# A change to a kernel

A Trainium2 kernel in raw Bass. Each change is traced through the code before it is run; then its result is given, and at the end why.

## The inputs

From the reference program:

~~~python
D_MODEL = 1024
BATCH = 1
SEQ = 512
DEPTH = 2
GRID_W = 64
CTX_LEN = 256
N_MIXERS = 2
N_SSD_LAYERS = (DEPTH + N_MIXERS - 1) // N_MIXERS
N_ATTN_LAYERS = DEPTH // N_MIXERS
EPS = 1e-6
SSD_EXPAND = 2
D_INNER = SSD_EXPAND * D_MODEL
SSD_HEADDIM = 64
SSD_HEADS = D_INNER // SSD_HEADDIM
SSD_GROUPS = 8
SSD_HPG = SSD_HEADS // SSD_GROUPS
D_STATE = 128
CONV_W = 5
SSD_CHUNK = 128
CONV_DIM = D_INNER + 2 * SSD_GROUPS * D_STATE
SSD_IN_DIM = 2 * D_INNER + 2 * SSD_GROUPS * D_STATE + 2 * SSD_HEADS
HEAD_DIM = 64
N_Q_HEADS = D_MODEL // HEAD_DIM
N_KV_HEADS = 4
Q_PER_KV = N_Q_HEADS // N_KV_HEADS
D_ATTN = N_Q_HEADS * HEAD_DIM
QKV_DIM = (N_Q_HEADS + 2 * N_KV_HEADS) * HEAD_DIM
ROPE_AXIS_DIM = HEAD_DIM // 2
ROPE_THETA = 10000.0
Q_BLOCK = 128
N_EXPERTS = 16
D_EXPERT = D_MODEL
EC_CAPACITY = 2
DEPTH_2 = 1
CHUNK = 64
N_MEM = 256
BRANCH_WIDTH = 512
N_BRANCH = 3
LRU_WIDTH = BRANCH_WIDTH
LRU_BLOCKS = 8
LRU_BLOCK = LRU_WIDTH // LRU_BLOCKS
CONV_WIDTH = 4
LRU_C = 8.0
def setup_inputs(seed=0):
    out = dict(first_inputs(seed))
    for name, value in second_inputs(seed + 1).items():
        if name != "x":
            out[name + "_2"] = value
    return out
def setup_inputs(seed=0):
    import zlib
    import numpy as np
    out = dict(_drawn_inputs(seed))
    spreads = {}
    factors = {'attn_q_norm_w': 8.0,
     'attn_k_norm_w': 8.0,
     'lru_b_a_2': 22.642,
     'lru_b_x_2': 8.0,
     'pool_scale_2': 4.909,
     'b_gate_2': 8.0,
     'g_mix_post_2': 3.454,
     'g_mem_pre_2': 4.44,
     'g_mem_kv_2': 2.959,
     'g_mem_post_2': 13.894,
     'g_ffn_pre_2': 11.422,
     'g_ffn_post_2': 22.021}
    for name, (base, spread) in spreads.items():
        noise = np.random.default_rng([zlib.crc32(name.encode()), seed]).standard_normal(out[name].shape)
        drawn = base * np.exp(spread * noise) if base else spread * noise
        out[name] = __import__('jax').numpy.asarray(drawn.astype(out[name].dtype))
    for name, factor in factors.items():
        out[name] = (out[name] * factor).astype(out[name].dtype)
    return out
~~~

## The kernel

This version passes the check below. Parts that the changes do not touch are left out, as marked.

~~~python
from contextlib import ExitStack
import numpy as np
import concourse.bass as bass
from concourse import mybir
F32 = mybir.dt.float32
F32R = mybir.dt.float32r
BF16 = mybir.dt.bfloat16
ALU = mybir.AluOpType
ACT = mybir.ActivationFunctionType
AX = mybir.AxisListType
P = 128
D = 1024
KD = D // P
LAT, CTX = 512, 256
NL, NC = LAT // P, CTX // P
NT = NL + NC
TOK = LAT + CTX
EPS = 1e-6
HALF = 512
DI = 2048
H = 32
HD = 64
# ... lines 23 to 31 left out
QH, KVH = 16, 4
# ... lines 33 to 35 left out
SLOTS = 3
# ... lines 37 to 47 left out
def flat(ap):
    return ap.rearrange("p a b -> p (a b)")
# ... lines 50 to 54 left out
        self.done = env.marks
        self.loaded = 0
        self.marks = 0
        self.blocks_p = 0
        self.ends = []
        self.hi, self.lo = env.hi, env.lo
        self.low_p, self.high_s = env.cut_sems
        self.act, self.highs = env.nc.scalar, 0
        self.limit = len(plan)
    def view(self, k, a, b):
        return self.slots[:, k % SLOTS, 0:a * b].rearrange("p (a b) -> p a b", a=a)
    def take(self, marks):
        first, before = len(self.ends), self.marks
# ... lines 68 to 72 left out
        before, blocks_before, out = self.marks, self.blocks_p, []
# ... lines 74 to 85 left out
        k, ks, cols, _ = blocks[m]
# ... lines 87 to 90 left out
        src, hi = views[k][:, ks, cols], self.part(self.hi, m, ks, cols)
# ... lines 92 to 95 left out
        k, ks, cols, _ = blocks[m]
        hi, lo = self.part(self.hi, m, ks, cols), self.part(self.lo, m, ks, cols)
# ... lines 98 to 103 left out
    def cut_after(self, act, blocks, views, m, marks):
        while m < len(blocks) and (m < CUTS or blocks[m - CUTS][3] <= marks):
            self.cut_high(act, blocks, views, m).then_inc(self.high_s, 1)
            m += 1
        return m
    def cut_rest(self, pool, blocks, views):
        for m in range(len(blocks)):
            self.highs += 1
            pool.wait_ge(self.high_s, self.highs)
            self.cut_low(pool, blocks, views, m)
    def part(self, x, m, ks, cols):
        a, b = ks.stop - ks.start, cols.stop - cols.start
        return x[:, m % CUTS, 0:a * b].rearrange("p (a b) -> p a b", a=a)
    def load_to(self, sp, end):
        while self.loaded < min(end, self.limit):
            k = self.loaded
            if k >= SLOTS:
                for sem, count in self.ends[k - SLOTS]:
                    sp.wait_ge(sem, count)
            src = self.plan[k]
            sp.dma_start(self.view(k, src.shape[1], src.shape[2]), src).then_inc(self.landed[k % SLOTS], 16)
            self.loaded += 1
# ... lines 126 to 129 left out
        self.ins, self.landed = env.ins, env.fed
# ... lines 131 to 138 left out
        src = src.rearrange("(k p) n -> p k n", p=P)
        dst = self.slots[c].rearrange("p (k n) -> p k n", k=src.shape[1])
# ... lines 141 to 147 left out
        self.env = env
        self.at = base
# ... lines 150 to 156 left out
    def sb(self, name, shape):
        size = int(np.prod(shape[1:]))
        self.at += size
        assert self.at <= AREA, (name, self.at)
        return carve(self.env, self.at - size, shape)
    def sbr(self, name, shape, dtype=F32R):
        self.at = -(-self.at // 8) * 8
        self.at += int(np.prod(shape[1:]))
        return carve_r(self.env, f"{name}_{self.env.stage}", self.at - int(np.prod(shape[1:])), shape, dtype)
    def sem(self, name):
        num = self.bank[self.n]
        self.n += 1
        return self.es.enter_context(self.env.nc.semaphore(f"{name}_{self.env.stage}", num))
# ... lines 170 to 173 left out
        def _(pool):
            pool.sem_clear(range(other[0], other[-1] + 1))
# ... lines 176 to 187 left out
def carve_r(env, name, at, shape, dtype=F32R):
# ... lines 189 to 205 left out
    nc, ins = env.nc, env.ins
# ... lines 207 to 210 left out
        loaded, masks, turned = st.sem("rows_loaded"), st.sem("masks_made"), st.sem("rows_turned")
        copied = st.sem("columns_copied")
        pieces = []
        at = 0
# ... lines 215 to 223 left out
        block = st.block()
        ps = env.ps
        @block.sync
        def _(sp):
            env.ring_.load_to(sp, 1)
            for i, s in enumerate(env.xin):
                sp.dma_start(env.x0[:, i, :], s).then_inc(env.x0_in, 16)
            env.ring_.load_to(sp, SLOTS)
# ... lines 232 to 257 left out
        def _(pe):
            pe.wait_ge(masks, 2)
            pe.wait_ge(loaded, 16 * (len(pieces) + 1))
            for t in range(tiles):
                pe.transpose(ps[:, t, 0:P], rows[:, t, :], env.ident[:]).then_inc(turned, 1)
        @block.vector
        def _(dve):
            for t in range(tiles):
                dve.wait_ge(turned, t + 1)
                dve.tensor_copy(env.cols[:, t * P:(t + 1) * P], ps[:, t, 0:P]).then_inc(copied, 1)
# ... lines 268 to 278 left out
def col(env, name, i=0):
# ... lines 280 to 282 left out
    def __init__(self, env, st, chunks, banks, keep=()):
        self.env, self.chunks, self.banks, self.keep = env, chunks, banks, keep
        self.n = len(chunks)
        self.cond, self.pick = st.sb("padded_conditions", [P, KD, 32]), st.sb("pick_rows", [P, 2])
        self.part = st.sb("partial_rows", [P, HALF])
        self.rows = st.sb("mod_rows", [2, self.n * HALF])
        self.ready, self.bias_in, self.copied = st.sem("conditions_ready"), st.sem("bias_in"), st.sem("partials_copied")
        self.summed, self.added, self.turned = st.sem("partials_summed"), st.sem("bias_added"), st.sem("mod_turned")
        self.filed, self.stored = st.sem("columns_filed"), st.sem("mod_stored")
        self.m0 = env.mods
        env.mods += self.n
    def end(self, i):
        self.env.ring_.ends.append([(self.env.mod_used, self.m0 + i + 1)])
        return len(self.env.ring_.ends) - 1
# ... lines 297 to 312 left out
        env, bank = self.env, self.banks[0]
# ... lines 314 to 324 left out
    def copy(self, act, i):
        act.wait_ge(self.env.mod_used, self.m0 + i + 1)
        if i >= 1:
            act.wait_ge(self.summed, i)
        act.activation(self.part, self.env.ps[:, self.banks[0], :], ACT.Copy).then_inc(self.copied, 1)
    def sums(self, pe, i):
        if i >= 1:
            pe.wait_ge(self.filed, i)
        pe.wait_ge(self.copied, i + 1)
        pe.matmul(self.env.ps[0:2, self.banks[1], :], self.pick, self.part, start=True, stop=True).then_inc(self.summed, 1)
    def add(self, dve, i):
        if i == 0:
            dve.wait_ge(self.bias_in, 16 * self.n)
        dve.wait_ge(self.summed, i + 1)
        s = self.place(i)
        dve.tensor_tensor(self.rows[:, s], self.env.ps[0:2, self.banks[1], :], self.rows[:, s], ALU.add).then_inc(self.added, 1)
    def turn(self, pe, i):
        pe.wait_ge(self.added, i + 1)
        for j in range(4):
            a = i * HALF + j * P
            tr = pe.transpose(self.env.ps[:, self.banks[1], 2 * j:2 * j + 2], self.rows[:, a:a + P], self.env.ident[0:2, 0:2])
        tr.then_inc(self.turned, 1)
    def file(self, dve, i):
        env, (layer, c) = self.env, self.chunks[i]
# ... lines 349 to 367 left out
    ps, ring = env.ps, env.ring_
# ... lines 369 to 372 left out
        mod = Modulate(env, st, [(0, c) for c in range(4)], (4, 5))
        whole = st.sb("features", [P, 4, HALF])
        junk = st.sb("squares", [P, D])
        ss, rstd = st.sb("mean_square", [P, NT]), st.sb("rstd", [P, NT])
        squared, eps_in, rooted, inverse = st.sem("squared"), st.sem("eps_in"), st.sem("rooted"), st.sem("rstd_ready")
        scaled, turned, out, high, low = (st.sem("rows_scaled"), st.sem("turned"), st.sem("features_out"), st.sem("high_parts"),
                                          st.sem("low_parts"))
        at = [mod.end(i) for i in range(mod.n)]
        block = st.block()
        @block.sync
        def _(sp):
            mod.start(sp)
            ring.load_to(sp, len(ring.ends) + SLOTS)
        @block.gpsimd
        def _(pool):
            mod.prepare(pool)
            for n, (o, m, u, k) in enumerate(groups):
                pool.wait_ge(out, n + 1)
                pool.tensor_copy(hh[:, k, o:o + m], whole[:, n % 4, 0:m]).then_inc(high, 1)
# ... lines 392 to 441 left out
def products(pe, out, x, y, start, stop):
    if not isinstance(x, tuple):
        return pe.matmul(out, x, y, start=start, stop=stop)
    for n, (a, b) in enumerate(((x[0], y[0]), (x[0], y[1]), (x[1], y[0]))):
        mm = pe.matmul(out, a, b, start=start and n == 0, stop=stop and n == 2)
    return mm
def norm_turn(env, base, src, hT, groups, width=D, token_out=None, load=None, keep=None, ssd=False):
    parts = isinstance(hT, tuple)
    ps, ring = env.ps, env.ring_
    nt = sum(g[1] for g in groups)
# ... lines 452 to 457 left out
            squares = st.sb("squares", [P, width])
            junk = lambda i: squares
        ss = st.sb("mean_square", [P, nt])
        rstd = st.sb("rstd", [P, nt])
        xn = token_out if token_out is not None else st.sb("scaled", [P, nt, width])
        x_in, squared, eps_in, rooted = st.sem("x_in"), st.sem("squared"), st.sem("eps_in"), st.sem("rooted")
        scaled, turned = st.sem("rows_scaled"), st.sem("turned")
# ... lines 465 to 472 left out
        block = st.block()
# ... lines 474 to 492 left out
        def _(pool):
            if ssd:
                pool.wait_ge(d_in, 16)
                for i in range(nt):
                    pool.wait_ge(xt_in[i % 2], 16 * (i // 2 + 1))
                    v = xb[:, i % 2, :].rearrange("p (h e) -> p h e", e=HD)
                    pool.tensor_tensor(v, v, dsk.unsqueeze(2).broadcast_to([P, H, HD]), ALU.mult).then_inc(dx, 1)
# ... lines 500 to 600 left out
    ps, ring, ins = env.ps, env.ring_, env.ins
# ... lines 602 to 616 left out
        conv, silu, turned, filed = st.sem("convolved"), st.sem("activated"), st.sem("turned"), st.sem("filed")
# ... lines 618 to 622 left out
        mod = Modulate(env, st, [(0, c) for c in range(4, 12)] + [(1, c) for c in range(4)], (6, 7), keep=(2, 3, 4, 5))
        first, at = len(ring.ends), []
        parts = [marked(HALF)] * nz + [marked(2 * H)] + [[(all_k, slice(f * P, (f + 1) * P), 2) for f in range(4)]] * nx
        m0, b0, blocks = ring.marks, ring.blocks_p, []
# ... lines 627 to 631 left out
        views = {k: ring.view(k, KD, 2 * H if n == nz else HALF) for n, k in enumerate(sorted({b[0] for b in blocks}))}
        closed = [(NT + 3) * (g // NT) + 3 + g % NT + 1 for g in range(NT * (nz + 1))]
        g0 = NT * (nz + 1)
        closed += [closed[-1] + n + 1 for n in range(2 * ft)]
        block = st.block()
# ... lines 637 to 724 left out
        def _(pool):
            mod.prepare(pool)
            ring.cut(pool, blocks, views)
# ... lines 728 to 785 left out
            def file(f):
                dve.wait_ge(turned, f + 1)
                b = 4
                if f >= 2:
                    dve.wait_ge(tm_out[f % 2], 16 * (f // 2))
                dve.tensor_copy(tm[:, f % 2, 0:HALF], ps[:, b, :])
                dve.tensor_copy(tm[:, f % 2, HALF:TOK], ps[:, b + 1, 0:2 * P])
                dve.drain().then_inc(filed, 1)
# ... lines 794 to 813 left out
def ssd_scan(env, t, base):
    ps = env.ps
    W = HPG * HD
    W4 = HPG * P
    with Stage(env, base) as st:
# ... lines 819 to 833 left out
        sums, sums_e, sums_v = st.sem("sums"), st.sem("sums_exp"), st.sem("sums_neg")
# ... lines 835 to 838 left out
        block = st.block()
# ... lines 840 to 938 left out
        def _(pool):
            pool.wait_ge(sums_e, 1)
            hv = lambda x: x.rearrange("p (h e) -> p h e", e=HD)
            def scale_x(m, g0, g1):
# ... lines 943 to 950 left out
                last = pool.tensor_tensor(hv(xde[:, m % 2, w]), hv(xdt[:, m % 2, w]), sp_(de), ALU.mult)
# ... lines 952 to 1008 left out
def project_add(env, base, X, hT, kd, tiles, gate=None, norm=None, load=None):
    parts = isinstance(hT, tuple)
    ps, ring = env.ps, env.ring_
# ... lines 1012 to 1017 left out
        junk = st.sb("squares", [P, D])
        ss = st.sb("mean_square", [P, n_t])
        rows_in, copied, eps_in, rooted, squared = (st.sem("rows_in"), st.sem("products_out"), st.sem("eps_in"),
                                                    st.sem("rooted"), st.sem("squared"))
        x_in = st.sem("x_in")
        marks = []
# ... lines 1024 to 1034 left out
        block = st.block()
        @block.gpsimd
        def _(pool):
            if parts:
                ring.cut_rest(pool, cuts, views)
        @block.sync
        def _(sp):
            for j, r in enumerate(rows):
                sp.dma_start(spread[:, j, :], r.partition_broadcast(P)).then_inc(rows_in, 16)
            for i, s in load or ():
                sp.dma_start(X[:, i, :], s).then_inc(x_in, 16)
            ring.load_to(sp, len(ring.ends) + SLOTS)
# ... lines 1047 to 1116 left out
def dispatch(env, layer, X, nt):
    ps = env.ps
# ... lines 1119 to 1122 left out
    with Stage(env, X_END) as st:
# ... lines 1124 to 1126 left out
        junk = st.sb("squares", [P, D])
        ss, rstd = st.sb("mean_square", [P, nt]), st.sb("rstd", [P, nt])
# ... lines 1129 to 1135 left out
        left = [st.sb(f"left_to_pick{i}", [rows, LAT]) for i in range(2)]
        val, at = st.sb("picked_values", [rows, PICK[0]]), st.sb("picked_at", [rows, PICK[0]])
        at_u = st.sb("picked_index", [rows, PICK[0]]).bitcast(mybir.dt.uint32)
        assert st.at <= FEED_AT
        w_in, squared, eps_in, rooted = st.sem("router_in"), st.sem("squared"), st.sem("eps_in"), st.sem("rooted")
# ... lines 1141 to 1144 left out
        turned, out_a, out_v = st.sem("turned"), st.sem("even_halves_out"), st.sem("odd_halves_out")
# ... lines 1146 to 1148 left out
        block = st.block()
# ... lines 1150 to 1175 left out
        def _(pool):
            pool.memset(aff, -1.0).then_inc(cleared, 1)
            pool.wait_ge(rows_in, 16 * (1 + 2 * len(segs)))
            for u in range(len(segs)):
                pool.tensor_scalar(gain[:, u, :], gain[:, u, :], 1.0, None, ALU.add)
                pool.drain()
                last = pool.tensor_tensor(gain[:, u, :], gain[:, u, :], weight, ALU.mult)
# ... lines 1183 to 1239 left out
        def _(dve):
# ... lines 1241 to 1282 left out
            for u, (o, m) in enumerate(segs):
                last = dve.tensor_tensor(aff[:, 0:m, 32 * u:32 * u + E], lg[:, o:o + m, :],
# ... lines 1285 to 1308 left out
def experts(env, layer, X, nt):
    ps, ring, feed = env.ps, env.ring_, env.feed
    segs = [(0, PICK[0], 0)] + ([(PICK[0], PICK[1], 1)] if nt > NL else [])
    S = sum(s[1] for s in segs)
# ... lines 1313 to 1325 left out
        g0, a0 = layer * 16 * (E // 2), layer * 16 * E
        turned, xgh_s, xgl_s = st.sem("gathered_turned"), st.sem("gathered_high"), st.sem("gathered_low")
        high, low_v, low_p, used = st.sem("high_parts"), st.sem("low_by_dve"), st.sem("low_by_pool"), st.sem("parts_used")
        sil, h2_s, t_s, th_s, tl_s = (st.sem("silu_done"), st.sem("hidden_done"), st.sem("hidden_turned"),
                                      st.sem("hidden_high"), st.sem("hidden_low"))
        y_s, g2_in, back = st.sem("rows_ready"), st.sem("row_gates_in"), st.sem("rows_back")
# ... lines 1332 to 1391 left out
            def products(out, x, xl, k, h, l, first, last):
                a, b = x[:, k * S:(k + 1) * S], xl[:, k * S:(k + 1) * S]
                pe.matmul(out, a, h, start=first, stop=False)
                pe.matmul(out, a, l, start=False, stop=False)
                return pe.matmul(out, b, h, start=False, stop=last)
# ... lines 1397 to 1540 left out
        def _(sp):
            ring.load_to(sp, len(ring.ends) + SLOTS)
        @block.gpsimd
        def _(pool):
            ring.cut_rest(pool, cuts, views)
# ... lines 1546 to 1580 left out
ALL_K = slice(0, KD)
def features(h, cols, tok, copies):
    return ALL_K, cols, [(lambda k, w: (w, tuple(x[:, k, tok] for x in h)), cols.stop - cols.start, tok.stop - tok.start, copies)]
def tokens(h, cols, tiles):
    groups = [((lambda k, w, t=t: (tuple(x[:, k, t * P:(t + 1) * P] for x in h), w)), P, cols.stop - cols.start, copies)
              for t, copies in tiles]
    step = min(KD, CUT // (cols.stop - cols.start))
    return [(slice(k, k + step), cols, groups) for k in range(0, KD, step)]
def tile(f):
    return slice(f * P, (f + 1) * P)
def copy_to(dst, func=ACT.Copy):
    return lambda act, s: act.activation(dst, s, func)
# ... lines 1593 to 1598 left out
        def _(pe):
            for k in range(kd):
                if k >= 8:
                    pe.wait_ge(left, k - 7)
                for t in range(nt):
                    tr = pe.transpose(ps[:, k % 8, t * P:(t + 1) * P], src[:, t, k * P:(k + 1) * P], env.ident[:])
                tr.then_inc(turned, 1)
        @block.vector
        def _(dve):
            for k in range(kd):
                dve.wait_ge(turned, k + 1)
                dve.tensor_copy(hT[:, k, :], ps[:, k % 8, 0:nt * P]).then_inc(left, 1)
        @block.sync
        def _(sp):
            env.ring_.load_to(sp, len(env.ring_.ends) + SLOTS)
# ... lines 1614 to 1627 left out
        def _(sp):
            env.ring_.load_to(sp, len(env.ring_.ends) + SLOTS)
# ... lines 1630 to 1733 left out
        def _(sp):
            env.ring_.load_to(sp, len(env.ring_.ends) + SLOTS)
# ... lines 1736 to 1828 left out
def attend_pairs(env, base, pairs, keys, scale):
# ... lines 1830 to 1832 left out
    with Stage(env, base) as st:
# ... lines 1834 to 1851 left out
        def _(sp):
            env.ring_.load_to(sp, len(env.ring_.ends) + SLOTS)
        @block.tensor
        def _(pe):
            def scores(n):
# ... lines 1857 to 1861 left out
                for r, a, b in ((0, HALF, keys), (1, 2 * keys - HALF, 2 * keys), (0, 0, HALF), (1, keys, 2 * keys - HALF)):
                    if (r, a) == (0, 0):
                        pe.wait_ge(middle, n + 1)
                    mm = pe.matmul(spot(n, a, b), qs[r][:, i], ks[r][:, a - r * keys:b - r * keys], start=True, stop=True,
                                   skip_group_check=True)
# ... lines 1867 to 1869 left out
            def turn(n):
                for t in range(2 * kt):
# ... lines 1872 to 1875 left out
                    tr = pe.transpose(spot(n, t * P, (t + 1) * P), prob[:, n % 2, t * P:(t + 1) * P], env.ident[:])
                    if t % 4 == 3:
                        tr.then_inc(turned, 1)
            def output(n):
# ... lines 1880 to 1882 left out
                for sem, count in copied(n):
# ... lines 1884 to 1886 left out
                for t in range(kt):
                    for r in range(2):
                        b = r * keys + t * P
                        pe.matmul(ps[rows[r], 6 + m % 2, a:a + P], vs[t], pT[:, n % 2, b:b + P], start=t == 0, stop=t == kt - 1,
                                  skip_group_check=True)
# ... lines 1892 to 1906 left out
        def _(act):
# ... lines 1908 to 1914 left out
            def copy_turned(n):
                for b in range(by_act(n)):
                    s = slice(b * HALF, (b + 1) * HALF)
                    act.wait_ge(turned, 3 * n + b + 1)
                    act.activation(pT[:, n % 2, s], spot(n, s.start, s.stop), ACT.Copy).then_inc(pT_a, 1)
            def leave(m):
                act.wait_ge(scaled, m + 1)
                p, a = m // 2, m % 2 * 2 * P
                act.activation(pairs[p][3][0][:, a:a + 2 * P], whole[:, m % 2, :], ACT.Copy).then_inc(high, 1)
# ... lines 1924 to 1932 left out
        def _(dve):
# ... lines 1934 to 1940 left out
            def invert(n):
                dve.wait_ge(exped, 2 * n + 2)
                dve.reciprocal(stat[:, 2 * (n % 2):2 * (n % 2) + 2, 3], stat[:, 2 * (n % 2):2 * (n % 2) + 2, 2]).then_inc(inverse, 1)
# ... lines 1944 to 1956 left out
            def leave(m):
                dve.wait_ge(high, m + 1)
                p, a = m // 2, m % 2 * 2 * P
                hi, lo = (x[:, a:a + 2 * P] for x in pairs[p][3])
                dve.tensor_tensor(lo, whole[:, m % 2, :], hi, ALU.subtract).then_inc(left, 1)
            maxima(0)
            for n in range(n_units):
                if n + 1 < n_units:
                    maxima(n + 1)
                invert(n)
                copy_turned(n)
                if n % 2 == 0 and n >= 2:
                    scale_out(n // 2 - 1)
                if n % 2 == 1 and n >= 3:
# ... lines 1971 to 1993 stand in the diff
            sp.dma_start(wk, ins["attn_k_norm_w"][0].partition_broadcast(P)).then_inc(w_in, 16)
# ... lines 1995 to 2092 stand in the diff
        ss = st.sb("mean_square", [P, nt])
        row = st.sb("weight_rows", [P, D])
        w_in, squared, eps_in, rooted = st.sem("weight_in"), st.sem("squared"), st.sem("eps_in"), st.sem("rooted")
        block = st.block()
        @block.sync
        def _(sp):
            sp.dma_start(row, weight.partition_broadcast(P)).then_inc(w_in, 16)
        @block.scalar
        def _(act):
            for t in range(nt):
                act.drain()
                act.activation(junk, X[:, t, :], ACT.Square, scale=float(D) ** -0.5, accum_out=ss[:, t:t + 1]).then_inc(squared, 1)
            act.wait_ge(eps_in, 1)
            act.activation(ss, ss, ACT.Sqrt).then_inc(rooted, 1)
        @block.vector
        def _(dve):
            dve.wait_ge(squared, nt)
            dve.tensor_scalar(ss, ss, EPS, None, ALU.add).then_inc(eps_in, 1)
            dve.wait_ge(rooted, 1)
            dve.reciprocal(ss, ss)
            dve.drain()
            dve.wait_ge(w_in, 16)
            for t in range(nt):
                dve.scalar_tensor_tensor(X[:, t, :], X[:, t, :], ss[:, t:t + 1], row, ALU.mult, ALU.mult)
PAD3, PAD15 = TAPS2 - 1, 15
class Gates:
    def __init__(self, env, st, h, chunks, banks, bufs):
# ... lines 2120 to 2123 left out
        self.ready, self.stored = st.sem("gates_ready"), [st.sem(f"gates{i}_stored") for i in range(bufs)]
# ... lines 2125 to 2134 left out
    def products(self, pe, u):
        ring = self.env.ring_
        if u >= 2:
            pe.wait_ge(self.ready, u - 1)
        pe.wait_ge(ring.low_p, self.b0 + u + 1)
        hi, lo = (ring.part(x, u, ALL_K, tile(u % 4)) for x in (ring.hi, ring.lo))
# ... lines 2141 to 2143 left out
        mm.then_inc(ring.done, 1)
    def sigmoid(self, act, u):
        dg, n = self.chunks[u // 4] // 3, self.chunks[u // 4] % 3
        act.wait_ge(self.env.ring_.done, self.m0 + u + 1)
        if u >= self.bufs:
            act.wait_ge(self.stored[u % self.bufs], 16 * (u // self.bufs))
        act.activation(self.gs[:, u % self.bufs, :], self.env.ps[:, self.banks[u % 2], :], ACT.Sigmoid,
                       bias=col(self.env, "b_gate_2", n * KD + dg * 4 + u % 4)).then_inc(self.ready, 1)
        self.highs(act, u + 1)
    def store(self, sp):
        ring = self.env.ring_
        for u in range(self.n):
            if u % 4 == 0:
                ring.load_to(sp, self.first + u // 4 + SLOTS)
            sp.wait_ge(self.ready, u + 1)
# ... lines 2159 to 2163 left out
def recurrence(env, base, lx, gate, yT, h, chunks):
    ps, ins = env.ps, env.ins
    with Stage(env, base) as st:
# ... lines 2167 to 2172 left out
        zeroed, w_in, conv = st.sem("blocks_zeroed"), st.sem("blocks_in"), st.sem("convolved")
        neg, ex, scl = st.sem("negated"), st.sem("exponent"), st.sem("scale_ready")
        sums, sig, th, done = st.sem("gate_sums"), st.sem("sigmoids"), st.sem("tanh_sqrt"), st.sem("tile_done")
# ... lines 2176 to 2178 left out
        def _(sp):
            sp.wait_ge(zeroed, 1)
            for m, name in enumerate(("lru_w_a_2", "lru_w_x_2")):
                for b in range(2):
                    src = ins[name][0].rearrange("(c b) i j -> b i c j", b=2)[b]
                    dst = wg[b * 64:(b + 1) * 64, m, :].rearrange("p (c j) -> p c j", c=4)[:, :, b * 64:(b + 1) * 64]
                    sp.dma_start(dst, src).then_inc(w_in, 16)
            gates.store(sp)
        @block.gpsimd
        def _(pool):
            for u in range(gates.n):
                gates.low(pool, u)
# ... lines 2191 to 2230 left out
        def _(dve):
# ... lines 2232 to 2243 left out
            for c in range(4):
                u = ua[:, c, :]
                dve.tensor_scalar(u, lx[:, c, 0:LAT], col(env, "conv_w_2", c), col(env, "conv_b_2", c), ALU.mult, ALU.add)
                for j in range(1, TAPS2):
                    dve.drain()
                    last = dve.scalar_tensor_tensor(u, lx[:, c, j:j + LAT], col(env, "conv_w_2", 4 * j + c), u, ALU.mult, ALU.add)
# ... lines 2250 to 2289 left out
        def _(sp):
            sp.dma_start(wp, env.ins["w_pool_2"][0].rearrange("g c d -> c g d")).then_inc(w_in, 16)
            gates.store(sp)
# ... lines 2293 to 2326 left out
        def _(pool):
            for u in range(gates.n):
                gates.low(pool, u)
                if u == 5:
                    pool.wait_ge(counted, 1)
                    for g in (0, 1):
                        window(pool, g, sums).then_inc(ready, 1)
# ... lines 2334 to 2399 left out
        def _(sp):
            for c in range(6):
                if c >= 2:
                    sp.wait_ge(used, 4 * (c - 1))
                sp.dma_start(gs[:, c % 2, :, :], env.gate_dram[4 * c:4 * c + 4, :, :].rearrange("f p t -> p f t")).then_inc(gates_in[c % 2], 16)
                ring.load_to(sp, first + c + SLOTS)
            ring.load_to(sp, len(ring.ends) + SLOTS)
# ... lines 2407 to 2439 left out
def ffn_hidden(env, base, h, a):
# ... lines 2441 to 2443 left out
    with Stage(env, base) as st:
# ... lines 2445 to 2451 left out
        def _(sp):
            ring.load_to(sp, len(ring.ends) + SLOTS)
        @block.tensor
        def _(pe):
            for c, m in enumerate(sizes):
                for part in range(2):
                    for f in range(m):
# ... lines 2459 to 2462 left out
                        hi, lo = (ring.part(x, n, ALL_K, tile(f)) for x in (ring.hi, ring.lo))
# ... lines 2464 to 2468 left out
        def _(pool):
            ring.cut_rest(pool, cuts, views)
        @block.scalar
        def _(act):
            n = ring.cut_after(act, cuts, views, 0, m0)
            for c, m in enumerate(sizes):
                for f in range(m):
                    act.wait_ge(ring.done, m0 + 8 * c + f + 1)
# ... lines 2477 to 2483 left out
        def _(dve):
            for c, m in enumerate(sizes):
                for f in range(m):
                    dve.wait_ge(ring.done, m0 + 8 * c + m + f + 1)
                    dve.wait_ge(act_s, 4 * c + f + 1)
                    w, hi, lo = whole[:, f % 2, :], a[0][:, 4 * c + f, :], a[1][:, 4 * c + f, :]
# ... lines 2490 to 2499 left out
        def _(sp):
            sp.dma_start(out[0].rearrange("(t p) d -> p t d", p=P), X[:, 0:NL, :]).then_inc(stored, 16)
            sp.wait_ge(stored, 16)
def build(nc, ins, out):
# ... lines 2504 to 2519 left out
    with ExitStack() as es:
# ... lines 2521 to 2524 left out
        env.hi = es.enter_context(nc.sbuf_tensor("weights_high", [P, CUTS, CUT], F32R))
        env.lo = es.enter_context(nc.sbuf_tensor("weights_low", [P, CUTS, CUT], F32R))
# ... lines 2527 to 2536 left out
        env.landed = [es.enter_context(nc.semaphore(f"slot{i}_landed")) for i in range(SLOTS)]
        env.marks = es.enter_context(nc.semaphore("matmul_marks"))
# ... lines 2539 to 2545 left out
        for b in range(2):
            held = ExitStack()
            nums = [held.enter_context(nc.semaphore(f"bank{b}_{i}")).num for i in range(32)]
            banks.append((held, nums))
# ... lines 2550 to 2552 left out
        chunks = []
        halves = lambda w, a, b: [kview(w, slice(c, min(c + HALF, b))) for c in range(a, b, HALF)]
        ada = [halves(ins["ada_w"][i], 0, 6 * D) for i in range(2)]
        chunks += ada[0][:4]
        w = ins["ssd_in_w"][0]
        nx = DI + 2 * G * NS
        between = ada[0][4:] + ada[1][:4]
        for n, chunk in enumerate(halves(w, 0, DI) + halves(w, DI + nx, DI + nx + 2 * H) + halves(w, DI, DI + nx)):
            chunks += [chunk] + between[n:n + 1]
        w = ins["ssd_out_w"][0]
        for n in range(2):
# ... lines 2564 to 2570 stand in the diff
        for c in range(6):
            a = 2760 + c % 3 * D + c // 3 * HALF
            chunks += halves(w, a, a + HALF)
        for c in range(6):
            chunks += halves(ins["w_branch_2"][0, c % 3], c // 3 * HALF, (c // 3 + 1) * HALF)
        chunks += halves(ins["w_out_2"][0], 0, D)
        chunks += halves(ins["w_mem_q_2"][0], 0, HALF) + halves(ins["w_mem_kv_2"][0], 0, D) + halves(ins["w_mem_o_2"][0], 0, D)
        w = ins["w_ffn_in_2"][0]
        for a in range(0, FF, HALF):
            b = min(a + HALF, FF)
            chunks += halves(w, a, b) + halves(w, FF + a, FF + b)
        w = ins["w_ffn_out_2"][0]
        for n in range(2):
            for a in range(0, FF, D):
                chunks.append(kview(w[a:min(a + D, FF), :], slice(n * HALF, (n + 1) * HALF)))
        moe_at.append(len(chunks))
        env.ring_, env.moe_at = Ring(env, chunks), moe_at
        env.ring_.limit = moe_at[0]
        env.feed = Feed(env)
        X = carve(env, 0, [P, NT, D])
# ... lines 2591 to 2597 left out
        b1 = base + 2 * KD * TOK
        env.x0, env.xin = carve(env, b1, [P, NT, D]), [src for _, src in xin]
# ... lines 2600 to 2603 left out
        ssd_scan(env, t, base + NT * DI)
        t.yT = carve(env, base + NT * DI, [P, 2 * KD, TOK])
        nw = lambda k: col(env, "ssd_norm_w", k)
        norm_turn(env, base + 2 * NT * DI, t.y, t.yT, [(0, NL, nw, None), (NL, NC, nw, None)], width=DI, token_out=t.y, ssd=True)
        md = env.mod_dram
        project_add(env, base + 2 * NT * DI, X, t.yT, 2 * KD, list(range(NT)),
                    gate=(lambda i: int(i >= NL), [md[0, 0, 2 * D:3 * D], md[0, 1, 2 * D:3 * D]]), load=xin)
        moe(env, 0, X, NT)
        q, kv = carve(env, X_END, [P, NL, D]), carve(env, X_END + NL * D, [P, NT, HALF])
        at = X_END + NL * D + NT * HALF
# ... lines 2614 to 2626 stand in the diff
            g = 2 * p // (QH // KVH)
            vs = [kv[:, t_, KVH * HD + g * HD:KVH * HD + (g + 1) * HD] for t_ in range(NT)]
            pairs.append(([qT[b, p, :] for b in halves_], [kT[b, g, :] for b in halves_], vs, tuple(x[:, p, :] for x in oT)))
        attend_pairs(env, top + KD * LAT, pairs, TOK, HD ** -0.5)
        project_add(env, at, X, oT, KD, list(range(NL)), gate=(lambda i: 0, [env.mod_dram[1, 0, 2 * D:3 * D]]))
        moe(env, 1, X, NL)
        norm_rows(env, X_END, X, NL, ins["final_norm_w"])
        NLD = NL * D
        hp = tuple(carve_r(env, "h_parts", (1 + n) * NLD, [P, KD, LAT]) for n in range(2))
        norm_turn(env, 3 * NLD, X, hp, [(0, NL, lambda k: col(env, "g_mix_pre_2", k), None)])
        spent = at = 3 * NLD
        part, place = {}, {}
        for name, shape in (("lx", [P, 4, PAD3 + LAT]), ("gate", [P, 4, LAT]), ("pool", [P, 4, PAD15 + LAT]), ("q", [P, 4, LAT]),
                            ("qi", [P, 4, LAT]), ("k", [P, LAT]), ("ki", [P, LAT]), ("v", [P, NL, HD]), ("wi", [P, NL, 8]),
                            ("ya", [P, 4, LAT]), ("yb", [P, 4, LAT]), ("yc", [P, 4, LAT])):
            part[name], place[name] = carve(env, at, shape), at
            at += int(np.prod(shape[1:]))
        all_ = slice(0, LAT)
        def wide(name, pad, func=ACT.Copy):
            def copies(f):
                dst = part[name][:, f, pad:pad + LAT]
# ... lines 2648 to 2658 left out
        jobs = [wide("lx", PAD3), wide("gate", 0, ACT.Gelu_apprx_tanh), wide("pool", PAD15), wide("q", 0)]
# ... lines 2660 to 2681 left out
        NM = 2
# ... lines 2683 to 2688 left out
        qT, kT, v = carve(env, at, [P, 4, LAT]), carve(env, at + 4 * LAT, [P, 4, NM * P]), carve(env, at + 6 * LAT, [P, NM, LAT])
# ... lines 2690 to 2695 left out
        heads = [(qT[:, h, :], kT[:, h, :], [v[:, m, h * P:(h + 1) * P] for m in range(NM)], tuple(x[:, h, :] for x in oT)) for h in range(4)]
# ... lines 2697 to 2718 left out
def kernel(**inputs):
# ... lines 2720 to 2725 left out
    for name in _INS:
        a = values[name]
        arrays[f"in_{name}"] = a
        ins[name] = nc.dram_tensor(f"in_{name}", a.shape, mybir.dt.from_np(a.dtype), kind="ExternalInput").ap()
# ... lines 2730 to 2733 left out
~~~

## The check

Each version is built for the chip and then run in the instruction-level simulator with its race detector on. The run must end, and the outputs must be finite and agree with the reference within bounds. A version can fail by a data race, a semaphore race, a deadlock, NaN or inf, wrong values, a read of memory that it has not written, or a refusal by the build. The simulator fills memory that was never written with NaN and refuses most reads of bytes that still belong to an earlier tile.

## Change 1, to the kernel above

~~~diff
--- before.py
+++ after.py
@@ -1971,23 +1971,46 @@
                     leave(n // 2 - 1)
             scale_out(n_units // 2 - 1)
             leave(n_units // 2 - 1)
-def qk_prepare(env, base, q, kv, qT, kT):
-    ps, ins = env.ps, env.ins
-    n_q, n_k = NL * QH, NT * KVH
+def project_qkv(env, base, q, kv, h, qT, kT):
+    ps, ins, ring = env.ps, env.ins, env.ring_
+    half = HD // 2
+    ns, quarter = [NT * KVH, 32, 32], NL * half
+    jobs = [(kv, 0, NT), (q, 0, NL), (q, HALF, NL)]
     with Stage(env, base) as st:
-        sq = st.sb("squares", [P, NL * D])
-        sq2 = st.sb("products", [P, NT * KVH * HD])
-        kk = st.sb("keys_twice", [P, NT, KVH * P])
-        ss = st.sb("head_rms", [P, n_q + n_k])
+        sq = st.sb("squares", [P, 4 * HALF])
+        ss = st.sb("head_rms", [P, 3, 32])
         wq, wk = st.sb("q_weight", [P, HD]), st.sb("k_weight", [P, HD])
-        cos, sin = st.sb("cos", [P, NL, HD // 2]), st.sb("sin", [P, NL, HD // 2])
-        w_in, eps_in, rooted, ready = st.sem("weights_in"), st.sem("eps_in"), st.sem("rooted"), st.sem("heads_ready")
-        turned, left = st.sem("turned"), st.sem("copied")
-        mod = Modulate(env, st, [(1, c) for c in range(4, 12)], (0, 1), keep=(2, 3, 4, 5))
-        at_mod = [mod.end(i) for i in range(mod.n)]
+        cos, sin = st.sb("cos", [P, NL, half]), st.sb("sin", [P, NL, half])
+        tables = st.sb("weighted_tables", [P, 2, 4 * NL * half])
+        w_in, left = st.sem("weights_in"), st.sem("sums_copied")
+        eps_in, rooted, ready = st.sem("eps_in"), st.sem("rooted"), st.sem("heads_ready")
+        turned, out_a, out_v = st.sem("turned"), st.sem("turned_copied_by_act"), st.sem("turned_copied_by_dve")
+        mod = Modulate(env, st, [(1, c) for c in range(4, 12)], (6, 7), keep=(2, 3, 4, 5))
+        at_mod = {}
+        cuts, m0, b0, marks = [], ring.marks, ring.blocks_p, []
+        for what in ("kv", "q", 0, 1, "q", 2, 3, 4, 5, 6, 7):
+            if isinstance(what, int):
+                at_mod[what] = mod.end(what)
+                continue
+            nt = NT if what == "kv" else NL
+            cuts += ring.take_cut([[(slice(k, k + 2), slice(0, HALF), nt if k == 6 else 1) for k in range(0, KD, 2)]])[0]
+        views = {k: ring.view(k, KD, HALF) for k in sorted({c[0] for c in cuts})}
         block = st.block()
-        k = kv[:, :, 0:KVH * HD]
-        heads = lambda x: x.rearrange("p t (h e) -> p t h e", e=HD)
+        g0 = [0, NT, NT + NL]
+        turns = [(kv, g, NT) for g in range(KVH)] + [(q, j, NL) for j in range(QH // 2)]
+        by_act = [True] * 8 + [True, False, True, False]
+        acts = lambda n: sum(by_act[:n])
+        flow = lambda n: (out_a, acts(n + 1)) if by_act[n] else (out_v, n + 1 - acts(n + 1))
+        def turned_at(n):
+            nt, b = turns[n][2], 2 * (n % 3)
+            return flat(ps[:, b:b + 2, :])[:, 0:nt * P]
+        def evacuate(eng, n):
+            dst = kT[:, turns[n][1], :] if turns[n][0] is kv else qT[:, turns[n][1], :]
+            eng.wait_ge(turned, n + 1)
+            if by_act[n]:
+                eng.activation(dst, turned_at(n), ACT.Copy).then_inc(out_a, 1)
+            else:
+                eng.tensor_copy(dst, turned_at(n)).then_inc(out_v, 1)
         @block.sync
         def _(sp):
             sp.dma_start(wq, ins["attn_q_norm_w"][0].partition_broadcast(P)).then_inc(w_in, 16)
@@ -1995,98 +2018,172 @@
             sp.dma_start(cos, ins["rope_cos"].rearrange("(t p) c -> p t c", p=P)).then_inc(w_in, 16)
             sp.dma_start(sin, ins["rope_sin"].rearrange("(t p) c -> p t c", p=P)).then_inc(w_in, 16)
             mod.start(sp)
-            env.ring_.load_to(sp, len(env.ring_.ends) + SLOTS)
+            ring.load_to(sp, len(ring.ends) + SLOTS)
             mod.store(sp)
             mod.kept(sp)
         @block.gpsimd
         def _(pool):
             mod.prepare(pool)
+            ring.cut_rest(pool, cuts, views)
+        @block.tensor
+        def _(pe):
+            def turn(n):
+                src, j, nt = turns[n]
+                if n < 3:
+                    pe.wait_ge(left, NT + 2 * NL)
+                else:
+                    pe.wait_ge(*flow(n - 3))
+                pe.wait_ge(ready, 1 if src is kv else 2 + j // 4)
+                v = turned_at(n)
+                for t in range(nt):
+                    w = slice(t * P, (t + 1) * P)
+                    if src is kv:
+                        for r in range(2):
+                            tr = pe.matmul(v[r * HD:(r + 1) * HD, w], kv[:, t, j * HD:(j + 1) * HD], env.ident[:], start=True, stop=True,
+                                           skip_group_check=True)
+                    else:
+                        tr = pe.transpose(v[:, w], q[:, t, j * P:(j + 1) * P], env.ident[:])
+                tr.then_inc(turned, 1)
+            m = 0
+            for j, (_, _, nt) in enumerate(jobs):
+                for b in range(4):
+                    pe.wait_ge(ring.low_p, b0 + m + 1)
+                    hi, lo = (ring.part(x, m, slice(2 * b, 2 * b + 2), slice(0, HALF)) for x in (ring.hi, ring.lo))
+                    for t in range(nt):
+                        g = g0[j] + t
+                        if b == 0 and g >= 6:
+                            pe.wait_ge(left, g - 5)
+                        for k in (2 * b, 2 * b + 1):
+                            mm = products(pe, ps[:, g % 6, :], tuple(x[:, k, t * P:(t + 1) * P] for x in h),
+                                          (hi[:, k % 2, :], lo[:, k % 2, :]), k == 0, k == KD - 1)
+                        if b == 3 or t == nt - 1:
+                            mm.then_inc(ring.done, 1)
+                    m += 1
+                    if j >= 1 and b % 2 == 0:
+                        mod.sums(pe, 2 * j - 2 + b // 2)
+                    if b % 2 == 1 and j + b > 1:
+                        if j >= 1:
+                            mod.turn(pe, 2 * j - 2 + b // 2)
+                        mod.products(pe, 2 * j - 1 + b // 2, at_mod[2 * j - 1 + b // 2])
+            turn(0)
+            turn(1)
+            mod.sums(pe, 4)
+            turn(2)
+            turn(3)
+            mod.turn(pe, 4)
+            mod.products(pe, 5, at_mod[5])
+            turn(4)
+            turn(5)
+            mod.sums(pe, 5)
+            turn(6)
+            turn(7)
+            mod.turn(pe, 5)
+            for i in (6, 7):
+                mod.products(pe, i, at_mod[i])
+                mod.sums(pe, i)
+                mod.turn(pe, i)
+            for n in range(8, 12):
+                turn(n)
         @block.scalar
         def _(act):
-            act.wait_ge(eps_in, 1)
-            act.activation(ss, ss, ACT.Sqrt).then_inc(rooted, 1)
-            for i in range(mod.n):
-                mod.copy(act, i)
+            def root(j):
+                act.wait_ge(eps_in, j + 1)
+                act.activation(ss[:, j, 0:ns[j]], ss[:, j, 0:ns[j]], ACT.Sqrt).then_inc(rooted, 1)
+            n_ = ring.cut_after(act, cuts, views, 0, m0)
+            marks = m0
+            for j, (dst, a, nt) in enumerate(jobs):
+                for b in range(3):
+                    marks += 1
+                    n_ = ring.cut_after(act, cuts, views, n_, marks)
+                    if b == 0 and j >= 1:
+                        root(j - 1)
+                    if b == 1 and j >= 1:
+                        mod.copy(act, 2 * j - 1)
+                for t in range(nt):
+                    marks += 1
+                    act.wait_ge(ring.done, marks)
+                    act.activation(dst[:, t, a:a + HALF], ps[:, (g0[j] + t) % 6, :], ACT.Copy).then_inc(left, 1)
+                n_ = ring.cut_after(act, cuts, views, n_, marks)
+                mod.copy(act, 2 * j)
+            evacuate(act, 0)
+            evacuate(act, 1)
+            root(2)
+            evacuate(act, 2)
+            evacuate(act, 3)
+            mod.copy(act, 5)
+            for n in range(4, 8):
+                evacuate(act, n)
+            mod.copy(act, 6)
+            mod.copy(act, 7)
+            for n in (8, 10):
+                evacuate(act, n)
         @block.vector
         def _(dve):
             dve.wait_ge(w_in, 64)
-            flat_q = flat(q)
-            dve.tensor_tensor(sq, flat_q, flat_q, ALU.mult)
-            s2 = sq2[:, 0:NT * KVH * HD].rearrange("p (t c) -> p t c", t=NT)
-            dve.tensor_tensor(s2, k, k, ALU.mult)
-            dve.drain()
-            dve.tensor_reduce(ss[:, 0:n_q], sq.rearrange("p (n e) -> p n e", e=HD), AX.X, ALU.add)
-            dve.tensor_reduce(ss[:, n_q:], sq2[:, 0:NT * KVH * HD].rearrange("p (n e) -> p n e", e=HD), AX.X, ALU.add)
-            dve.drain()
-            dve.tensor_scalar(ss, ss, 1.0 / HD, EPS, ALU.mult, ALU.add).then_inc(eps_in, 1)
-            dve.wait_ge(rooted, 1)
-            dve.reciprocal(ss, ss)
-            dve.drain()
-            done = 0
-            for x, nt, nh, at, w in ((q, NL, QH, 0, wq), (k, NT, KVH, n_q, wk)):
+            for i, w in enumerate((wq, wk)):
+                for n, (x, o) in enumerate(((cos, 0), (sin, half), (cos, half), (sin, 0))):
+                    dve.tensor_tensor(tables[:, i, n * quarter:(n + 1) * quarter].rearrange("p (t c) -> p t c", t=NL), x,
+                                      w[:, o:o + half].unsqueeze(1).broadcast_to([P, NL, half]), ALU.mult)
+            def filed(i):
+                mod.add(dve, i)
+                mod.file(dve, i)
+            def scale(j, x, nt, nh, wait):
+                n = ns[j]
+                s3 = sq[:, 0:n * HD].rearrange("p (t c) -> p t c", t=nt)
+                dve.wait_ge(left, wait)
+                dve.tensor_tensor(s3, x, x, ALU.mult)
+                dve.drain()
+                r = ss[:, j, 0:n]
+                dve.tensor_reduce(r, sq[:, 0:n * HD].rearrange("p (n e) -> p n e", e=HD), AX.X, ALU.add)
+                dve.drain()
+                dve.tensor_scalar(r, r, 1.0 / HD, EPS, ALU.mult, ALU.add).then_inc(eps_in, 1)
+                if j == 2:
+                    filed(4)
+                dve.wait_ge(rooted, j + 1)
+                dve.reciprocal(r, r)
+                dve.drain()
                 for t in range(nt):
-                    if t % 2 == 1:
-                        mod.add(dve, done)
-                        mod.file(dve, done)
-                        done += 1
                     xt = x[:, t, :].rearrange("p (h e) -> p h e", e=HD)
-                    shape = [P, nh, HD]
-                    dve.tensor_tensor(xt, xt, ss[:, at + t * nh:at + (t + 1) * nh].unsqueeze(2).broadcast_to(shape), ALU.mult)
-                    dve.drain()
-                    dve.tensor_tensor(xt, xt, w.unsqueeze(1).broadcast_to(shape), ALU.mult)
-            dve.drain()
-            half = HD // 2
-            for x, nh in ((q, QH), (k, KVH)):
-                for t in range(NL):
-                    shape = [P, nh, half]
-                    xt = x[:, t, :].rearrange("p (h e) -> p h e", e=HD)
-                    lo, hi = xt[:, :, 0:half], xt[:, :, half:HD]
-                    c, s = cos[:, t, :].unsqueeze(1).broadcast_to(shape), sin[:, t, :].unsqueeze(1).broadcast_to(shape)
-                    a, b, d, e = (sq[:, i * nh * half:(i + 1) * nh * half].rearrange("p (h e) -> p h e", e=half) for i in range(4))
-                    dve.tensor_tensor(a, lo, c, ALU.mult)
-                    dve.tensor_tensor(b, hi, s, ALU.mult)
-                    dve.tensor_tensor(d, hi, c, ALU.mult)
-                    dve.tensor_tensor(e, lo, s, ALU.mult)
-                    dve.drain()
-                    dve.tensor_tensor(lo, a, b, ALU.subtract)
-                    dve.tensor_tensor(hi, d, e, ALU.add)
-                    dve.drain()
-                    if done < mod.n:
-                        mod.add(dve, done)
-                        mod.file(dve, done)
-                        done += 1
-            for t in range(NT):
-                for r in range(2):
-                    dve.tensor_copy(kk[:, t, :].rearrange("p (h r e) -> p h r e", r=2, e=HD)[:, :, r, :],
-                                    k[:, t, :].rearrange("p (h e) -> p h e", e=HD))
+                    dve.tensor_tensor(xt, xt, r[:, t * nh:(t + 1) * nh].unsqueeze(2).broadcast_to([P, nh, HD]), ALU.mult)
+                dve.drain()
+            def rope(x, w, nh, t):
+                xt = x[:, t, :].rearrange("p (h e) -> p h e", e=HD)
+                lo, hi = xt[:, :, 0:half], xt[:, :, half:HD]
+                o = [sq[:, (4 * (t % 2) + i) * 256:(4 * (t % 2) + i) * 256 + nh * half].rearrange("p (h e) -> p h e", e=half) for i in range(4)]
+                for i, src in enumerate((lo, hi, hi, lo)):
+                    a = i * quarter + t * half
+                    dve.tensor_tensor(o[i], src, tables[:, w, a:a + half].unsqueeze(1).broadcast_to([P, nh, half]), ALU.mult)
+                dve.drain()
+                dve.tensor_tensor(lo, o[0], o[1], ALU.subtract)
+                dve.tensor_tensor(hi, o[2], o[3], ALU.add)
+            k = kv[:, :, 0:KVH * HD]
+            scale(0, k, NT, KVH, NT)
+            filed(0)
+            for t in range(NL):
+                rope(k, 1, KVH, t)
+            for t in range(NL, NT):
+                xt = k[:, t, :].rearrange("p (h e) -> p h e", e=HD)
+                dve.tensor_tensor(xt, xt, wk.unsqueeze(1).broadcast_to([P, KVH, HD]), ALU.mult)
             dve.drain().then_inc(ready, 1)
-            n = 0
-            for j in range(QH // 2):
-                dve.wait_ge(turned, n + 1)
-                dve.tensor_copy(qT[:, j, :], ps[:, 2 * (n % 4), :]).then_inc(left, 1)
-                n += 1
-            for g in range(KVH):
-                dve.wait_ge(turned, n + 1)
-                b = 2 * (n % 4)
-                dve.tensor_copy(kT[:, g, :], ps[:, b:b + 2, :].rearrange("p a b -> p (a b)")[:, 0:TOK]).then_inc(left, 1)
-                n += 1
-        @block.tensor
-        def _(pe):
-            for i in range(mod.n):
-                mod.products(pe, i, at_mod[i])
-                mod.sums(pe, i)
-                mod.turn(pe, i)
-            pe.wait_ge(ready, 1)
-            n = 0
-            for src, nt, m in ((q, NL, QH // 2), (kk, NT, KVH)):
-                for j in range(m):
-                    if n >= 4:
-                        pe.wait_ge(left, n - 3)
-                    for t in range(nt):
-                        tr = pe.transpose(ps[:, 2 * (n % 4) + t // 4, (t % 4) * P:(t % 4 + 1) * P], src[:, t, j * P:(j + 1) * P],
-                                          env.ident[:])
-                    tr.then_inc(turned, 1)
-                    n += 1
+            filed(1)
+            scale(1, q[:, :, 0:HALF], NL, 8, NT + NL)
+            filed(2)
+            rope(q[:, :, 0:HALF], 0, 8, 0)
+            rope(q[:, :, 0:HALF], 0, 8, 1)
+            filed(3)
+            rope(q[:, :, 0:HALF], 0, 8, 2)
+            rope(q[:, :, 0:HALF], 0, 8, 3)
+            dve.drain().then_inc(ready, 1)
+            scale(2, q[:, :, HALF:D], NL, 8, NT + 2 * NL)
+            rope(q[:, :, HALF:D], 0, 8, 0)
+            filed(5)
+            for t in range(1, NL):
+                rope(q[:, :, HALF:D], 0, 8, t)
+            dve.drain().then_inc(ready, 1)
+            filed(6)
+            filed(7)
+            for n in (9, 11):
+                evacuate(dve, n)
 def norm_rows(env, base, X, nt, weight):
     with Stage(env, base) as st:
         junk = st.sb("squares", [P, D])
@@ -2564,7 +2661,8 @@
             for c in range(2):
                 chunks.append(kview(w[c * D:(c + 1) * D, :], slice(n * HALF, (n + 1) * HALF)))
         moe_at = [len(chunks)]
-        chunks += halves(ins["attn_qkv_w"][0], 0, 1536) + ada[1][4:] + halves(ins["attn_out_w"][0], 0, D)
+        qkv = halves(ins["attn_qkv_w"][0], 0, 1536)
+        chunks += [qkv[2], qkv[0]] + ada[1][4:6] + [qkv[1]] + ada[1][6:] + halves(ins["attn_out_w"][0], 0, D)
         moe_at.append(len(chunks))
         w = ins["w_in_2"][0]
         chunks += halves(w, 0, 2048) + halves(w, 2048, 2176) + halves(w, 2176, 2688) + halves(w, 2688, 2760)
@@ -2614,13 +2712,9 @@
         hp = tuple(carve_r(env, "h_parts", at + n * KD * TOK, [P, KD, TOK]) for n in range(2))
         norm_turn(env, at + 2 * KD * TOK, X, hp, [(0, NL, mc(1, 0), mc(0, 0)), (NL, NC, mc(1, 1), mc(0, 1))])
         half = slice(0, HALF)
-        jobs = [(KD, HALF, tokens(hp, half, [(t_, copy_to(q[:, t_, n * HALF:(n + 1) * HALF])) for t_ in range(NL)]))
-                for n in range(2)]
-        jobs.append((KD, HALF, tokens(hp, half, [(t_, copy_to(kv[:, t_, :])) for t_ in range(NT)])))
-        project(env, at + 2 * KD * TOK, jobs)
         qT, kT = carve(env, at, [P, QH // 2, LAT]), carve(env, at + QH // 2 * LAT, [P, KVH, TOK])
         top = at + QH // 2 * LAT + KVH * TOK
-        qk_prepare(env, top, q, kv, qT, kT)
+        project_qkv(env, at + 2 * KD * TOK, q, kv, hp, qT, kT)
         oT = carve_r(env, "outputs_high", X_END, [P, KD, LAT]), carve_r(env, "outputs_low", top, [P, KD, LAT])
         pairs, halves_ = [], [slice(r * HD, (r + 1) * HD) for r in range(2)]
         for p in range(QH // 2):
~~~

### Trace

1. Hunks in order.
 - `qk_prepare` becomes `project_qkv`: new `sq`, `ss` [P,3,32], `tables`; semaphores `left`, `out_a`, `out_v`; `Modulate` moved to banks (6, 7); ring cuts taken inside the stage.
 - The engine bodies are rewritten. The projection uses banks 0..5, `turn` uses bank pairs 0..5, and `kk` is gone.
 - The chunk plan becomes kv, q0, two modulation chunks, q1, six modulation chunks.
 - The caller drops `project` and starts the stage at `at + 2 * KD * TOK`, with `qT` and `kT` still at `at`.

2. Does the plan match the order of ends? `[qkv[2], qkv[0]] + ada[1][4:6] + [qkv[1]] + ada[1][6:]` gives kv, q0, m0, m1, q1, m2..m7. The tuple `("kv", "q", 0, 1, "q", 2, ...)` registers the same order. `qkv[2]` is columns 1024..1535, so keys and values are right.

3. Space, in words. Old: base X_END+14336, then 4096+1536+3072+88+128+256 and Modulate 256+2+512+4096, ending at X_END+28378. New: base X_END+7168+12288 = X_END+19456, then 2048+96+128+256+1024+4866, ending at X_END+27874. This is below a top that already built. Semaphores: 8 plus Modulate's 8, against a bank of 32.

4. Marks. A kv chunk takes 1+1+1+6 = 9, a q chunk 7. PE increments once per b for b = 0..2 (`t == nt - 1`) and once per t at b = 3, so 9, 7, 7. ACT counts three, then one per t. Its copies wait for m0+4..m0+9, then 13..16, then 20..23. Counts agree.

5. Projection banks. g = 0..5 take banks 0..5; g = 6 waits `left` 1, g = 9 waits 4, g = 10 (bank 4) waits 5, g = 13 (bank 1) waits 8, the copy of g = 7. Each open accumulation group has its own bank, so no `start` clears another group's bits; the Trainium skill's PSUM page makes that clear cover one bank by the written quadrants. Modulation stays in 6 and 7.

6. Modulation order on PE. Job 0, b = 3: products(0). Job 1: sums(0), turn(0), products(1), sums(1), turn(1), products(2). Job 2: sums(2), turn(2), products(3), sums(3), turn(3), products(4). Tail: sums(4), turn(4), products(5), sums(5), turn(5), then 6 and 7. Every `products(i+1)` follows `sums(i)`, which waits `copied` i+1, so bank 6 is read before being rewritten. Bank 7 is held by `filed` and `added`.

7. Can job 1 lock up? PE at b = 1 waits in turn(0) for `added` 1. DVE reaches `filed(0)` only after `rooted` 1. ACT runs `root(0)` after `cut_after` at mark m0+10. With four cut slots (the value is left out) that call cuts block 8, from q1, whose slot needs the end of q0. If that end counts lowered blocks, block 7's high part was cut after mark 9, Pool lowers it without PE progress, and q1 lands. An end counted in matmul marks would close a cycle. The body of `take_cut` is left out; `blocks_before` beside `self.blocks_p` is printed there, and no printed line shows a cycle.

8. The rest of job 1. Cutting block 9 needs mark 11, which PE raises before turn(0). `mod.copy(act, 1)` needs products(1), freed by `filed(0)`. copy(2) needs turn(1), hence `filed(1)`, which DVE runs after the key rotation and before `scale(1)`. No dependence on `root(1)`.

9. Job 2. All twelve blocks are already cut, so `root(1)` waits only for `eps_in` 2, raised after `left` 10. Then filed(2) frees turn(2); copy(3) sits at b = 1; filed(3) follows two rotations and frees turn(3) and products(4); copy(4) follows the last projected copy.

10. Tail. PE turn(0), turn(1) need `left` 14 and `ready` 1, both given. sums(4) uses copy(4). DVE puts filed(4) after `eps_in` 3 but before waiting `rooted` 3; ACT does evacuations 0 and 1, then root(2), 2, 3, then copy(5). products(5) needs the add of filed(4), which needs only sums(4); its file also needs `mod.turn(pe, 4)`. Turns 4 and 5 wait `ready` 2 and evacuations 1 and 2, already ahead of copy(5). sums(5) follows copy(5); turn(7) needs evacuation 4, next on ACT. filed(5) needs no PE work later than `mod.turn(pe, 5)`. Evacuations 5..7 precede copy(6). The order completes.

11. Ring loads there: m2 needs m0 used, m3 needs m1, m4 needs q1's end, m5 needs m2. Each is earlier in PE order than the products that consume the new chunk. `mod.store` follows all loads on SP, but no printed wait depends on those stores mid-stage.

12. Turn banks: pairs n % 3, and turn(n) waits `flow(n - 3)`. turn(11) waits `flow(8)` = (`out_a`, 9): evacuations 0..7 and 8. DVE's 9 and 11 count on `out_v`, so each semaphore has one incrementing engine.

13. Key duplication. The old `kk` put each head twice before a transpose. The new matmul has `lhsT` = kv[:, t, 64 columns] and `ident` moving, so it yields the 64 x 128 transpose at output partitions 0 and 64, both legal column-tile starts. Six 128-column pieces never straddle a 512-column bank. All operands are written before `ready` 1.

14. Do `kT` and `qT` overwrite `hp` too early? They span at..at+7168, within both parts. Evacuation 0 is on ACT after it has waited for the final projection mark, and the Trainium skill's TensorE page says matmuls finish in program order. No read of `h` remains.

15. DVE hazards. `rope` alternates two halves of `sq` (8 x 256 = 2048). The half used at t is rewritten at t+2, with t+1's drain between. `scale(1)` and `scale(2)` follow the drain carrying `ready`. Table writes precede several drains. ACT's writes of q columns HALF:D are disjoint from DVE's first half, and `scale(2)` waits `left` 14.

16. Values. Tables are cos·w_lo, sin·w_hi, cos·w_hi, sin·w_lo against (lo, hi, hi, lo): exactly the weighted rotation, reassociated. Context key tiles 4 and 5 get `wk` alone, as the old loop did. Head counts 24, 32, 32 fit `ss`. Value columns 256..511 stay untouched.

17. Weighing: waits, banks, aliases and values close on printed lines. The riskiest new access is ACT writing `kT` over `hp`, closed by `act.wait_ge(ring.done, marks)` through the last mark. The remaining exposure is the unseen slot-end rule in step 7, which could only bring a deadlock. The forecast is a pass.

Verdict before the run: it passes the check (chance of passing: 82 in 100).

### Result

The version passed the check.

## Why change 1 passed

A near version was refused by the build:

~~~text
AssertionError: matmul: the stationary operand (lhsT) lowers to [[34848, 128], [0, 2], [1, 64]], which must be a [K, M] pattern with exactly one free dimension (got 3 dims including the partition dim); slice or rearrange lhsT so its free dims merge (the compiler back end: "RHS AP can only have one free dimension")
  line 2716, in build: project_qkv(env, at + 2 * KD * TOK, q, kv, hp, qT, kT)
  line 2027, in project_qkv: @block.tensor
  line 2065, in _: turn(0)
  line 2042, in turn: tr = pe.matmul(v[:, t * P:(t + 1) * P], x, env.ident[:], start=True, stop=True, is_transpose=True)
~~~

From that version to this one:

~~~diff
--- before.py
+++ after.py
@@ -1975,4 +1975,5 @@
     ps, ins, ring = env.ps, env.ins, env.ring_
     half = HD // 2
+    ns, quarter = [NT * KVH, 32, 32], NL * half
     jobs = [(kv, 0, NT), (q, 0, NL), (q, HALF, NL)]
     with Stage(env, base) as st:
@@ -2036,9 +2037,11 @@
                 v = turned_at(n)
                 for t in range(nt):
+                    w = slice(t * P, (t + 1) * P)
                     if src is kv:
-                        x = kv[:, t, j * HD:(j + 1) * HD].unsqueeze(1).broadcast_to([P, 2, HD])
+                        for r in range(2):
+                            tr = pe.matmul(v[r * HD:(r + 1) * HD, w], kv[:, t, j * HD:(j + 1) * HD], env.ident[:], start=True, stop=True,
+                                           skip_group_check=True)
                     else:
-                        x = q[:, t, j * P:(j + 1) * P]
-                    tr = pe.matmul(v[:, t * P:(t + 1) * P], x, env.ident[:], start=True, stop=True, is_transpose=True)
+                        tr = pe.transpose(v[:, w], q[:, t, j * P:(j + 1) * P], env.ident[:])
                 tr.then_inc(turned, 1)
             m = 0
@@ -2115,6 +2118,4 @@
             for n in (8, 10):
                 evacuate(act, n)
-        ns = [NT * KVH, 32, 32]
-        quarter = NL * half
         @block.vector
         def _(dve):
~~~

The pass holds because every trip closes: marks run 9, 7, 7, banks 0 to 5 belong to the projection and then to the turns, and 6 and 7 to the modulation.

The easiest place to break was the doubled key head, which now has no `kk` buffer. The near version repeated the head inside the stationary operand with `.unsqueeze(1).broadcast_to([P, 2, HD])`. Its message prints that operand as `[[34848, 128], [0, 2], [1, 64]]`: the zero step over 2 and the unit step over 64 cannot merge, so `turn(0)`, the first key turn, was refused.

The deciding rule comes from the message: `lhsT` must have exactly one free dimension. The pages do not state it.

This version repeats the matmul instead. In `for r in range(2)`, `kv[:, t, j * HD:(j + 1) * HD]` is a plain slice with one free dimension of 64. With `env.ident[:]` moving, each trip writes 64 x 128 to `v[r * HD:(r + 1) * HD, w]`, at partitions 0 and 64, which the TensorE page lists as column-tile starts. Nothing accumulates across the two, as both have `start=True, stop=True`. The query path keeps one 128-column slice in `pe.transpose`.

On a chip. No chip run of this version is shown, and a pass in the simulator leaves that open.

The trace in hindsight. The forecast was right. Step 13 decided it: it works out the 64-column `lhsT` and the output starts 0 and 64. It does not name the one-free-dimension rule, which the slice meets.

Recounted: the space ends at X_END+28378 before and X_END+27874 after, `left` reaches 14, and `turn(11)` waits `out_a` 9.

Step 7 rests on left-out lines, the bodies of `take_cut` and the value of `CUTS`, taken as four; steps 8 and 9 inherit that value for which block is cut at which mark. The pass settles, in the simulator, the doubt of steps 7 and 17 about a slot end that might close a cycle.

To carry over. When a duplication or broadcast moves from a buffer into a matmul operand, write out the stationary operand's [step, count] pairs and check that its free dimensions merge into one; a zero-step repeat over a 64-element slice does not.
